# A change to a kernel

A Trainium2 kernel in Tile. Each change is traced through the code before it is run; then its result is given, and at the end why.

## The inputs

From the reference program:

~~~python
D_MODEL = 1024
BATCH = 1
SEQ = 512
DEPTH = 1
MEM_LEN = 256
EPS = 1e-6
SSD_HEADS = 16
SSD_HEAD_DIM = 64
SSD_WIDTH = SSD_HEADS * SSD_HEAD_DIM
SSD_GROUPS = 4
SSD_STATE = 128
CONV_WIDTH = 4
SSD_CHUNK = 128
CONV_CH = SSD_WIDTH + 2 * SSD_GROUPS * SSD_STATE
DA_HEADS = 8
DA_HEAD_DIM = 64
DA_V_DIM = 2 * DA_HEAD_DIM
DA_WIDTH = DA_HEADS * DA_V_DIM
Q_BLOCK = 128
NUM_BUCKETS = 32
MAX_DISTANCE = 128
IN_SIZES = (SSD_WIDTH, CONV_CH, SSD_HEADS, DA_WIDTH, DA_WIDTH, DA_WIDTH)
IN_WIDTH = SSD_WIDTH + CONV_CH + SSD_HEADS + 3 * DA_WIDTH
MIX_WIDTH = SSD_WIDTH + DA_WIDTH
CROSS_HEADS = 4
CROSS_HEAD_DIM = D_MODEL // CROSS_HEADS
D_FF = 2816
kernel_name = 'hymba_ssd_diffattn_macaron_layer'
~~~

The reference program's inputs, by name, type and shape:

~~~text
x: float32 [1, 512, 1024]
mem: float32 [1, 256, 1024]
norm_ffn1_w: float32 [1, 1024]
ffn1_w_in: float32 [1, 1024, 5632]
ffn1_w_out: float32 [1, 2816, 1024]
norm_mix_w: float32 [1, 1024]
w_in_mix: float32 [1, 1024, 6160]
conv_w: float32 [1, 4, 2048]
conv_b: float32 [1, 2048]
dt_bias: float32 [1, 16]
a_log: float32 [1, 16]
d_skip: float32 [1, 16]
ssd_norm_w: float32 [1, 1024]
lambda_q1: float32 [1, 64]
lambda_k1: float32 [1, 64]
lambda_q2: float32 [1, 64]
lambda_k2: float32 [1, 64]
subln_w: float32 [1, 128]
rel_bias: float32 [32, 8]
w_out_mix: float32 [1, 2048, 1024]
norm_cross_w: float32 [1, 1024]
norm_mem_w: float32 [1, 1024]
w_cq: float32 [1, 1024, 1024]
w_ck: float32 [1, 1024, 1024]
w_cv: float32 [1, 1024, 1024]
w_co: float32 [1, 1024, 1024]
norm_ffn2_w: float32 [1, 1024]
ffn2_w_in: float32 [1, 1024, 5632]
ffn2_w_out: float32 [1, 2816, 1024]
norm_final_w: float32 [1024]
~~~

## The kernel

This version passes the check below. Parts that the changes do not touch are left out, as marked.

~~~python
from contextlib import ExitStack, contextmanager
from itertools import chain, islice
import math
import numpy as np
import concourse.bass as bass
import concourse.tile as tile
from concourse import mybir
from concourse.masks import make_identity, make_upper_triangular
F32 = mybir.dt.float32
R32 = mybir.dt.float32r
AF = mybir.ActivationFunctionType
ALU = mybir.AluOpType
AX = mybir.AxisListType
P = 128
T = 512
D = 1024
KT = D // P
NF = 22
MEM = 256
EPS = 1e-6
NPLAIN = 6
THIRDS = ((0, 8), (8, 8), (16, 6))
THIRDS2 = ((0, 6), (6, 8), (14, 8))
NUM_BUCKETS = 32
MAX_DISTANCE = 128
RW = 640
NSLOT = 55
NHALF = 16
LEAD = 4
W = {"h0": 3.4, "hs": 3.3, "hv": 2.08, "hp": 6.75}
W |= {"g0": 8.28, "gc": 0.75, "gx": 0.92, "gb": 2.59, "gs": 0.51, "gt": 2.0, "gd": 6.9, "gy": 0.38, "gq": 11.02, "gn": 6.52}
W |= {"v": 21.8, "c0": 4.97, "cs": 3.0, "ct": 4.82}
SPLIT, AHEAD = 5, 2
MASKED = 8e30
B11, B12, B21, B22 = range(4)
LAMBDA_INIT = 0.8 - 0.6 * math.exp(-0.3 * 0)
C_FFN1, C_MIX, C_CROSS, C_MEM, C_FFN2, C_SSD = (8 * i for i in range(6))
C_CONVB = 48
C_CONVW = 64
C_SUBLN = 128
C_DSKIP = 129
NPAR = 137
class Order:
    def __init__(self):
        self.t = 0.0
        self.dense = []
        self.chains = []
    def add(self, gen):
        self.dense.append(gen)
    def spawn(self, gen, after=0.0):
        self.chains.append([self.t + after, gen])
    def step(self, c):
        try:
            c[0] = self.t + next(c[1])
        except StopIteration:
            self.chains.remove(c)
    def run(self):
        blocked = None
        while self.dense or self.chains:
# ... lines 60 to 65 left out
            if self.dense and blocked is None:
# ... lines 67 to 70 left out
                continue
            c = min(self.chains, key=lambda c: c[0])
            self.t = max(self.t, c[0])
            self.step(c)
def body(tc, a, dbg=None):
# ... lines 76 to 78 left out
    cp = ctx.enter_context(tc.tile_pool(name="cp", bufs=1))
    wp = ctx.enter_context(tc.tile_pool(name="wp", bufs=3))
    sp = ctx.enter_context(tc.tile_pool(name="sp", bufs=NSLOT))
    tiny = ctx.enter_context(tc.tile_pool(name="tiny", bufs=6))
    acc_p = ctx.enter_context(tc.tile_pool(name="accp", bufs=4, space=bass.MemoryType.PSUM))
    aux_p = ctx.enter_context(tc.tile_pool(name="auxp", bufs=4, space=bass.MemoryType.PSUM))
    dram = ctx.enter_context(tc.tile_pool(name="dram", bufs=1, space=bass.MemoryType.DRAM))
    uid = [0]
    def nm(s):
        uid[0] += 1
        return f"{s}_{uid[0]}"
    def s2(s, dt=F32, shape=(P, T)):
        if math.prod(shape[1:]) <= T // 2:
            return sp.tile(list(shape), dt, tag="s1", name=nm(s), bufs=NHALF)
        return sp.tile(list(shape), dt, tag="s2", name=nm(s))
    def s4(s):
        return sp.tile([P, 4, T // 2], F32, tag=s, name=nm(s), bufs=1)
    def small(s, n, bufs=None):
        return tiny.tile([P, n], F32, tag=s, name=nm(s), bufs=bufs)
    def acc(s, shape=(P, T)):
        return acc_p.tile(list(shape), F32, tag="acc", name=nm(s))
    def aux(s, shape=(P, T)):
        return aux_p.tile(list(shape), F32, tag="aux", name=nm(s))
    def dump(name, t):
        if dbg and name in dbg:
            nc.sync.dma_start(dbg[name], t.bitcast(F32) if t.dtype == R32 else t)
    last, start, last_sum, recent, newest, newest_mm = [], [], [], [], [], []
    V, S, G = nc.vector, nc.scalar, nc.gpsimd
    od = Order()
    def mm(out, w, x, start, stop):
        od.t += (1 if w.dtype == R32 else 4) * (x.free_size() + 8) / 2400
        newest_mm[:] = [nc.tensor.matmul(out, w, x, start=start, stop=stop).ins]
    def transpose(out, x):
        od.t += 2 * (P + 8) / 2400
        nc.tensor.transpose(out, x, ident)
    def split_into(hi, lo, src, scale=None):
        if scale is None:
            return (
                S.activation(hi, src, AF.Copy),
                V.tensor_tensor(lo, src, hi.bitcast(F32), ALU.subtract),
            )
        return (
            S.activation(hi, src, AF.Copy, scale=scale),
            V.scalar_tensor_tensor(lo, src, scale, hi.bitcast(F32), ALU.mult, ALU.subtract),
        )
    def split(s, src, scale=None, half=False, n=T):
        if half:
            both = s2(s, R32, (P, 2, T // 2))
            hi, lo = both[:, 0], both[:, 1]
        else:
            hi, lo = s2(s + "h", R32, (P, n)), s2(s + "l", R32, (P, n))
        last[:] = [i.ins for i in split_into(hi, lo, src, scale)]
        return hi, lo
    def load_w(src, n=D):
        raw = wp.tile([P, n], F32, tag="wr", name=nm("wr"), bufs=6)
        nc.sync.dma_start(raw, src)
        hi = wp.tile([P, n], R32, tag="wh", name=nm("wh"))
        lo = wp.tile([P, n], R32, tag="wl", name=nm("wl"))
        with ExitStack() as after:
            for i in start:
                after.enter_context(tc.issue_after(i))
            recent[:] = [i.ins for i in split_into(hi, lo, raw)]
        return hi, lo
    @contextmanager
    def behind(ins):
        with ExitStack() as after:
            for i in ins:
                after.enter_context(tc.issue_after(i))
            yield
    H = T // 2
    S1, S2, S3, S4 = "S1", "S2", "S3", "S4"
    def halves(t):
        return t.rearrange("p (f t) -> p f t", f=2)
    def hl(pair, sl):
        return pair[0][:, sl], pair[1][:, sl]
    def sums_of(b11, b21, b22, b12, pair=None):
        return next(r for r in sums_in_steps(b11, b21, b22, b12, pair) if r)
# ... lines 156 to 169 left out
    def block_sums(k0, gain, blocks):
        fe, fo = s2("fe"), s2("fo")
        V.tensor_scalar(fe, x[k0], par[:, gain + k0 : gain + k0 + 1], None, ALU.mult)
        V.tensor_scalar(fo, x[k0 + 1], par[:, gain + k0 + 1 : gain + k0 + 2], None, ALU.mult)
        return blocks | sums_of(fe[:, :H], fe[:, H:], fo[:, H:], fo[:, :H])
    def of_halves(even, odd):
        lo, hi = slice(0, H), slice(H, T)
        return {"11": hl(even, lo), "12": hl(odd, lo), "22": hl(odd, hi)}
    def add_product(ps, w, xs, which, first, ks=None):
        wh, wl = w
        n = len(xs)
        for f in range(2):
            out = ps[:, f * H : (f + 1) * H]
            for kp in ks or range(n):
                wc = slice((f * n + kp) * P, (f * n + kp + 1) * P)
                xh, xl = xs[kp][which]
                for j, (a_, b_) in enumerate(((wh, xh), (wh, xl), (wl, xh))):
                    od.t += (H + 32) / 2400
                    newest_mm[:] = [nc.tensor.matmul(out, a_[:, wc], b_, start=first and f == 0 and kp == 0 and j == 0, stop=kp == n - 1 and j == 2, skip_group_check=True).ins]
                yield
    def raw_w(src, *more, n=D):
        raw = wp.tile([P, n], F32, tag="wr", name=nm("wr"), bufs=6)
        nc.sync.dma_start(raw, src)
        for m in more:
            last_sum[:] = [G.dma_start(raw, m, accum_op=ALU.add).ins]
        return raw
    def split_w(raw):
        hi = wp.tile([P, raw.shape[1]], R32, tag="wh", name=nm("wh"))
        lo = wp.tile([P, raw.shape[1]], R32, tag="wl", name=nm("wl"))
        newest[:] = [split_into(hi, lo, raw)[0].ins]
        return hi, lo
    def quad(xs, src, ready, fresh=False):
# ... lines 202 to 206 left out
        else:
            t, m3, m2, m7 = raw_w(b12, b11), raw_w(b22), raw_w(b21), raw_w(b12, b22)
            t2 = t4 = t
        a_ps = acc("qa")
        e_ps = acc("qe")
        b_ps = acc("qb")
        w1, w5 = split_w(m1), split_w(t)
        second = list(newest)
# ... lines 215 to 247 left out
    def mm3(ps, w, x, first, last, wc=slice(None), xc=slice(None)):
        (wh, wl), (xh, xl) = w, x
        mm(ps, wh[:, wc], xh[:, xc], first, False)
        mm(ps, wh[:, wc], xl[:, xc], False, False)
        mm(ps, wl[:, wc], xh[:, xc], False, last)
    def proj(ps, w, xs, ks=None):
        n = len(xs)
        for k in ks or range(n):
            mm3(ps, w, xs[k], k == 0, k == n - 1, wc=slice(k * P, (k + 1) * P))
            yield
    par = cp.tile([P, NPAR], F32, name="par")
    nc.sync.dma_start(par, a["par"])
    x, wa = [], []
    for k in range(KT):
        xk = cp.tile([P, T], F32, name=f"x{k}")
# ... lines 263 to 267 left out
    ident = cp.tile([P, P], F32, name="ident")
    make_identity(nc, ident)
    ones = cp.tile([P, P], F32, name="ones")
    V.memset(ones, 1.0)
    ones_r = cp.tile([P, P], R32, name="ones_r")
    S.activation(ones_r, ones, AF.Copy)
    for _ in range(7):
        nc.tensor.matmul(acc("init"), ones_r, ones_r[:, None, :].to_broadcast([P, 4, P]), start=True, stop=True)
    mhalf = cp.tile([P, 4], F32, name="mhalf")
    V.memset(mhalf, -0.5)
    euler = cp.tile([P, 1], F32, name="euler")
    V.memset(euler, math.e)
    tri = cp.tile([P, P], F32, name="tri")
    make_upper_triangular(nc, tri, val=1.0)
    triq = cp.tile([P, P], F32, name="triq")
    make_upper_triangular(nc, triq, val=0.25)
    def inv_rms_cols(ps, nb, scale, eps):
        v = small("nv", nb)
        V.tensor_scalar(v, ps, scale, eps, ALU.mult, ALU.add)
        col = small("ncol", nb, bufs=6)
        G.tensor_tensor(col, v, mhalf[:, :nb], ALU.pow)
        return col
    def row_of(col, nb, first, second):
        ch = tiny.tile([P, nb], R32, tag="ch", name=nm("ch"))
        V.tensor_copy(ch, col)
        cl = small("cl", nb)
        V.tensor_tensor(cl, col, ch.bitcast(F32), ALU.subtract)
        pr = aux("nrow", (P, nb * P))
        for j, (eng, c) in enumerate(((first, ch.bitcast(F32)), (second, cl))):
            diag = s2("ndiag", R32, (P, nb, P))
            eng.tensor_tensor(diag, ident[:, None, :].to_broadcast([P, nb, P]), c[:, :, None].to_broadcast([P, nb, P]), ALU.mult)
            with behind(list(newest_mm)):
                mm(pr, ones_r, diag.rearrange("p a b -> p (a b)"), j == 0, j == 1)
        return pr
    class Stat:
        def __init__(self, n_tok=T):
            self.n = n_tok
            self.acc = None
            self.row = None
        def add(self, xk):
            if self.acc is None:
                self.acc = s2("nacc", shape=(P, self.n))
                S.activation(self.acc, xk, AF.Square)
            else:
                sq = s2("nsq", shape=(P, self.n))
                S.activation(sq, xk, AF.Square)
                V.tensor_tensor(self.acc, self.acc, sq, ALU.add)
        def finish(self, apart=2.5):
            nb = self.n // P
            ps = aux("nps", (P, nb))
            for b in range(nb):
                mm(ps[:, b : b + 1], self.acc[:, b * P : (b + 1) * P], ones[:, 0:1], True, True)
            self.col = inv_rms_cols(ps, nb, 1.0 / D, EPS)
            yield apart
            pr = row_of(self.col, nb, V, V)
            self.row = s2("row", shape=(P, nb * P))
            S.activation(self.row, pr, AF.Copy)
    def make_h(k, c):
        return split("hm", x[k], par[:, c + k : c + k + 1])
    def normed(st, c, dst):
        yield from st.finish()
        hf = {}
        for k in range(KT + 1):
            if k < KT:
                hf[k] = s2("hf")
                V.scalar_tensor_tensor(hf[k], x[k], par[:, c + k : c + k + 1], st.row, ALU.mult, ALU.mult)
            if k > 0:
                dst.append(split("hn", hf.pop(k - 1)))
                yield 1.6
    def gated(pg, pu, row):
        gate = s2("gate")
        V.tensor_tensor(gate, pg, row, ALU.mult)
        th = s2("th")
        S.activation(th, gate, AF.Tanh, scale=0.5)
        V.scalar_tensor_tensor(gate, th, 1.0, gate, ALU.add, ALU.mult)
        if pu is not None:
            V.tensor_tensor(gate, pu, gate, ALU.mult)
        return gate
    def ffn_quads(xs, wq, st, nq, made, places, sums=None, fresh=False):
        for q in range(nq):
# ... lines 348 to 352 left out
            for i in range(2):
                row = st.row[:, None, i * H : (i + 1) * H].to_broadcast([P, 2, H])
                V.tensor_tensor(gate[:, 2 * i : 2 * i + 2], halves(gs[i]), row, ALU.mult)
            S.activation(th, gate, AF.Tanh, scale=0.5)
            V.scalar_tensor_tensor(gate, th, 1.0, gate, ALU.add, ALU.mult)
            for i in range(2):
# ... lines 359 to 361 left out
    def whole_tiles(g):
        def made(th):
            for f in range(2):
                g.append(split("g", th[:, 2 * f : 2 * f + 2].rearrange("p a b -> p (a b)")))
        return made
    BY_TILE = slice(0, None, 2), slice(1, None, 2)
    BY_BLOCK = slice(0, None, 3), slice(1, 3)
    def block_tiles(g, n):
        def steps(th, blocks, apart):
            b11 = [s2("g11" + p_, R32, (P, H)) for p_ in "hl"]
            split_into(*b11, th[:, 0])
            blocks["11"] = tuple(b11)
            yield apart
            for sums in sums_in_steps(*(th[:, i] for i in range(4)), pair=(th[:, 0:2], th[:, 1:3])):
                blocks |= sums or {}
                yield apart
            raw = split("g", th[:, 2:4].rearrange("p a b -> p (a b)"))
            lo, hi = slice(0, H), slice(H, T)
            blocks |= {"22": hl(raw, lo), "12": hl(raw, hi)}
        def made(th):
            g.append({})
            if len(g) < n:
                od.spawn(steps(th, g[-1], 2.9), 2.9)
            else:
                for _ in steps(th, g[-1], 0.0):
                    pass
        return made
    def ffn_first(h, wa):
        ps = [acc("pa"), aux("pa"), acc("pa"), aux("pa")]
        for k in range(KT):
            for n in range(4):
                mm3(ps[n], wa[k], h[k], k == 0, k == KT - 1, wc=slice(n * P, (n + 1) * P))
            yield
        yield ps[0], ps[2]
        yield ps[1], ps[3]
    def ffn1(h, wa, on_final, at_out):
        row4, xs = None, []
        wq, plain = iter(a["f1q"]), a["f1i"]
        for ti, (_, nf) in enumerate(THIRDS):
            g = []
            nq = nf // 2
            if ti == 0:
                for made in ffn_first(h, wa):
                    if made is None:
                        yield
                    else:
                        g.append(split("g", gated(*made, st1.row)))
                row4 = s2("row4")
                V.tensor_scalar(row4, st1.row, 0.25, None, ALU.mult)
                for n in range(NPLAIN - 2):
                    xs.append(block_sums(2 * n, C_FFN1, of_halves(h[2 * n], h[2 * n + 1])))
                    pg, pu = acc("pg"), acc("pu")
                    yield from proj(pg, load_w(plain[n][0]), h)
                    yield from proj(pu, load_w(plain[n][1]), h)
                    g.append(split("g", gated(pg, pu, st1.row)))
                nq -= NPLAIN // 2
            yield from ffn_quads(xs, wq, st1, nq, whole_tiles(g), BY_TILE)
            at_out(ti)
            for o in range(KT):
                po = acc("po")
                yield from proj(po, load_w(a[f"f1o{ti}"][o], nf * P), g)
                upd = s2("upd")
                V.tensor_tensor(upd, po, row4, ALU.mult)
                V.tensor_tensor(x[o], x[o], upd, ALU.add)
                if ti == len(THIRDS) - 1:
                    on_final(o)
    st1 = Stat()
    h1, wa_s = [], []
    for k in range(KT):
        h1.append(make_h(k, C_FFN1))
        wa_s.append(split("wa", wa[k]))
    start.extend(last)
    with tc.issue_after(start[0]):
        for k in range(KT):
            st1.add(x[k])
    st_mix, h = Stat(), []
    def beside(ti):
        if ti == 1:
            od.spawn(prepare())
            od.spawn(memory_norm())
        elif ti == 2:
            od.spawn(memory_prep(hm))
    def fin1(o):
        st_mix.add(x[o])
        if o == KT - 1:
            od.spawn(normed(st_mix, C_MIX, h), 3.0)
            od.spawn(block_sums_in_dram(), 60.0)
    od.spawn(st1.finish(), 18.0)
    od.add(ffn1(h1, wa_s, fin1, beside))
    nlam = cp.tile([P, 1], F32, name="nlam")
    wsub = cp.tile([P, 1], F32, name="wsub")
    dskh = cp.tile([P, 8], F32, name="dskh")
    rel_d = dram.tile([8, RW], F32, name="rel_d")
    rel_z = dram.tile([8, P, RW + 1], F32, name="rel_z")
    def prepare():
        lamv = cp.tile([P, 4, 64], F32, name="lamv")
        yield 0.0
        nc.sync.dma_start(lamv, a["lam"].partition_broadcast(P))
        lamp = small("lamp", 64, bufs=2)
        lsum = small("lsum", 2, bufs=1)
        for j in range(2):
            V.tensor_tensor(lamp, lamv[:, 2 * j, :], lamv[:, 2 * j + 1, :], ALU.mult)
            V.reduce_sum(lsum[:, j : j + 1], lamp, axis=AX.X)
        lexp = small("lexp", 2, bufs=1)
        G.tensor_tensor(lexp, euler[:, 0:1].to_broadcast([P, 2]), lsum, ALU.pow)
        V.tensor_tensor(nlam, lexp[:, 1:2], lexp[:, 0:1], ALU.subtract)
        V.tensor_scalar(nlam, nlam, -LAMBDA_INIT, None, ALU.add)
        V.tensor_scalar(wsub, par[:, C_SUBLN : C_SUBLN + 1], 1.0 - LAMBDA_INIT, None, ALU.mult)
        V.tensor_scalar(dskh, par[:, C_DSKIP : C_DSKIP + 8], 0.5, None, ALU.mult)
        rel_sb = s2("rel_sb", shape=(NUM_BUCKETS, 8))
        nc.sync.dma_start(rel_sb, a["rel_bias"])
        hot = [s2("hot", shape=(NUM_BUCKETS, H)) for _ in range(2)]
        for i in range(2):
            nc.sync.dma_start(hot[i], a["hot"][:, i * H : (i + 1) * H])
        rel_far = s2("rel_far", shape=(8, RW - T))
        V.memset(rel_far, MASKED)
        nc.gpsimd.dma_start(rel_d[:, T:], rel_far)
        yield 7.5
        prel = aux("prel", (8, T))
        for i in range(2):
            mm(prel[:, i * H : (i + 1) * H], rel_sb, hot[i], True, True)
        for i in range(2):
            S.activation(hot[i][:8], prel[:, i * H : (i + 1) * H], AF.Copy, scale=-8.0)
            nc.gpsimd.dma_start(rel_d[:, i * H : (i + 1) * H], hot[i][:8])
        nc.gpsimd.dma_start(rel_z[:, :, :RW], rel_d[:, None, :].to_broadcast([8, P, RW]))
    def bc_c(t):
        return t[:, None, :].to_broadcast([P, 4, 16])
    def flat(t):
        return t.rearrange("p a b -> p (a b)")
    def col64(s):
        return cp.tile([P, 4, 16], F32, name=s)
    cum, cdec, dend, dth = col64("cum"), col64("cdec"), col64("dend"), col64("dth")
    cum_d = dram.tile([16, T], F32, name="cum_d")
    def steps_dense():
        wdt = s2("wdt", shape=(P, KT, 16))
        nc.sync.dma_start(wdt, a["wdt"])
        wdts = s2("wdts", R32, (P, KT, 2, 16))
        S.activation(wdts[:, :, 0, :], wdt, AF.Copy)
        V.tensor_tensor(wdts[:, :, 1, :], wdt, wdts[:, :, 0, :].bitcast(F32), ALU.subtract)
        pdt = acc("pdt", (32, T))
        for k in range(KT):
            for j in range(2):
                mm(pdt, wdts[:, k].rearrange("p a b -> p (a b)"), h[k][j], k == 0 and j == 0, k == KT - 1 and j == 1)
            yield
        od.spawn(steps(pdt), 0.0)
    def steps(pdt):
        dtf = s2("dtf", shape=(32, T))
        S.activation(dtf, pdt, AF.Copy)
        ii = s2("ii", shape=(32, 16))
        nc.gpsimd.dma_start(ii, a["ii"])
        hb = s2("hb", shape=(P, 2, 16))
        nc.gpsimd.dma_start(hb, a["hb"].partition_broadcast(P))
        yield 4.5
        pdk = aux("pdk", (P, 4, 16))
        for c in range(4):
            mm(pdk[:, c, :], dtf[:, c * P : (c + 1) * P], ii, True, True)
        dtr, dta, dtz, dte, dtp, la = (s2("dt", shape=(P, 4, 16)) for _ in range(6))
        V.tensor_tensor(dtr, pdk, bc_c(hb[:, 0]), ALU.add)
        S.activation(dta, dtr, AF.Abs)
        S.activation(dte, dta, AF.Exp, scale=-1.0)
        V.tensor_scalar(dtz, dte, 2.0, None, ALU.add)
        V.reciprocal(dtz, dtz)
        V.tensor_tensor(dtz, dtz, dte, ALU.mult)
        V.tensor_tensor(dte, dtz, dtz, ALU.mult)
        V.tensor_scalar(dtp, dte, 1.0 / 19, None, ALU.mult)
        for n in range(17, 2, -2):
            V.scalar_tensor_tensor(dtp, dtp, 1.0 / n, dte, ALU.add, ALU.mult)
        V.scalar_tensor_tensor(dtp, dtp, 1.0, dtz, ALU.add, ALU.mult)
        V.tensor_scalar(dtr, dtr, 0.0, None, ALU.max)
        V.scalar_tensor_tensor(dtr, dtp, 2.0, dtr, ALU.mult, ALU.add)
        dump("dt", dtr)
        ea = small("ea", 16, bufs=1)
        G.tensor_tensor(ea, euler[:, 0:1].to_broadcast([P, 16]), hb[:, 1], ALU.pow)
        V.scalar_tensor_tensor(la, dtr, -1.0, bc_c(ea), ALU.mult, ALU.mult)
        V.tensor_scalar(dth, dtr, 0.5, None, ALU.mult)
        yield 7.5
        pcum = aux("pcum", (P, 2, 64))
        mm(pcum[:, 0], tri, flat(la), True, True)
        mm(pcum[:, 1], ones, flat(la), True, True)
        V.tensor_copy(flat(cum), pcum[:, 0])
        V.tensor_tensor(flat(dend), pcum[:, 1], flat(cum), ALU.subtract)
        S.activation(flat(cdec), pcum[:, 1], AF.Exp)
        S.activation(dend, dend, AF.Exp)
        V.tensor_scalar(dend, dend, 0.5, None, ALU.mult)
        yield 1.5
        pct = aux("pct", (64, P))
        ct_h = s2("ct_h", shape=(P, 16, 4))
        V.tensor_copy(ct_h, cum.rearrange("p c h -> p h c"))
        transpose(pct, flat(ct_h))
        ct_sb = s2("ct_sb", shape=(64, P))
        V.tensor_copy(ct_sb, pct)
        nc.gpsimd.dma_start(cum_d.rearrange("h (c t) -> (h c) t", t=P), ct_sb)
        for j in range(2):
            decays(0, j)
        dump("cum", cum)
    ya = [None] * 8
    vs = {}
    def values(hg):
        if hg == 0:
            yield lambda: len(h) == KT
        ps = [acc("pv") for _ in range(4)]
        for k2 in range(KT // 2):
            wh, wl = load_w(a["wv"][hg, k2])
            for k in (2 * k2, 2 * k2 + 1):
                wc = slice((k % 2) * T, (k % 2 + 1) * T)
                for t in range(4):
                    mm3(ps[t], h[k], (wh, wl), k == 0, k == KT - 1, wc=slice(t * P, (t + 1) * P), xc=wc)
                    yield
        vs[hg] = [split("v", p) for p in ps]
    def queries_keys(hd):
        pq = acc("pq")
        yield from proj(pq, load_w(a["wq"][hd]), h)
        q = split("q", pq, -1.0)
        bias = s2("bias")
        S.dma_start(bias, bass.AP(rel_z.tensor, rel_z.offset + hd * P * (RW + 1) + P - 1, [[RW, P], [1, T]]))
        pk = acc("pk")
        yield from proj(pk, load_w(a["wk"][hd]), h)
        kq = split("k", pk)
        od.spawn(head(hd, q, kq, bias), W["h0"] + (W["v"] if hd % 4 == 0 else 0.0))
    def head(hd, q, kq, bias):
        es, w0, w1 = {}, {}, {}
        sm = [small("sm", 4) for _ in range(2)]
        def scores(i):
            n = P * (i + 1)
            ps = [aux("ps") for _ in range(2)]
            for j, (u, w) in enumerate(((0, 0), (0, 1), (1, 0))):
                for c in range(2):
                    pc = slice(64 * c, 64 * c + 64)
                    mm(ps[c][:, :n], q[u][pc, i * P : (i + 1) * P], kq[w][pc, :n], j == 0, j == 2)
            es[i] = []
            for c in range(2):
                ec = s2("ec", shape=(P, n))
                mn = small("mn", 1, bufs=8)
                V.tensor_tensor_reduce(out=ec[:, :n], in0=ps[c][:, :n], in1=bias[:, T - n :], scale=0.125, scalar=3e38, op0=ALU.add, op1=ALU.min, accum_out=mn)
                S.activation(ec[:, :n], ec[:, :n], AF.Exp, bias=mn, scale=-1.0, accum_out=sm[c][:, i : i + 1])
                es[i].append(ec)
        def combine(i):
            n = P * (i + 1)
            e = es[i]
            rc = small("rc", 1)
            V.reciprocal(rc, sm[1][:, i : i + 1])
            rl = small("rl", 1)
            V.scalar_tensor_tensor(rl, sm[0][:, i : i + 1], nlam, rc, ALU.mult, ALU.mult)
            V.scalar_tensor_tensor(e[0][:, :n], e[1][:, :n], rl, e[0][:, :n], ALU.mult, ALU.add)
            e.pop()
        def turn(j):
            n = P * (4 - j)
            pt = aux("pt")
            for i in range(j, 4):
                transpose(pt[:, (i - j) * P : (i - j + 1) * P], es[i][0][:, j * P : (j + 1) * P])
            if n <= T // 2:
                both = s2("wt", R32, (P, 2, n))
                w0[j], w1[j] = both[:, 0], both[:, 1]
            else:
                w0[j], w1[j] = s2("wt", R32, (P, n)), s2("wt", R32, (P, n))
            split_into(w0[j], w1[j], pt[:, :n])
        for s in range(6):
            if s < 4:
                scores(3 - s)
            if 1 <= s < 5:
                combine(4 - s)
            if s >= 2:
                turn(5 - s)
            yield W["hs"]
        es.clear()
        while hd // 4 not in vs:
            yield 1.0
        v = vs[hd // 4]
        hs = slice((hd % 4) * P, (hd % 4 + 1) * P)
        po = aux("po")
        for j in range(4):
            mm3(po[:, j * P :], v[j], (w0[j], w1[j]), j == 0, j == 3, wc=hs)
        w0.clear()
        w1.clear()
        of = s2("of")
        S.activation(of, po, AF.Copy)
        yield W["hv"]
        pt = aux("ptk")
        for b in range(4):
            transpose(pt[:, b * P : (b + 1) * P], of[:, b * P : (b + 1) * P])
        ss = small("ss", 4)
        junk = s2("junk", shape=(P, P))
        for b in range(4):
            S.activation(junk, pt[:, b * P : (b + 1) * P], AF.Square, accum_out=ss[:, b : b + 1])
        ev = small("ev", 4)
        V.scalar_tensor_tensor(ev, sm[0], EPS, sm[0], ALU.mult, ALU.mult)
        V.scalar_tensor_tensor(ev, ss, 1.0 / P, ev, ALU.mult, ALU.add)
        rr = small("rr", 4)
        G.tensor_tensor(rr, ev, mhalf, ALU.pow)
        on = s2("on", shape=(P, 4, P))
        V.tensor_tensor(on, pt.rearrange("p (a b) -> p a b", b=P), rr[:, :, None].to_broadcast([P, 4, P]), ALU.mult)
        yield W["hp"]
        pt = aux("pot")
        for b in range(4):
            transpose(pt[:, b * P : (b + 1) * P], on[:, b])
        ya[hd] = split("ya", pt, wsub)
        dump(f"ya_{hd}", ya[hd][0])
    def out_attn(hg, o0, o1, prep=False):
        if prep:
            od.spawn(memory_prep(hm2, 1.5), 4.0)
        yield lambda: all(y is not None for y in ya[4 * hg : 4 * hg + 4])
        heads = ya[4 * hg : 4 * hg + 4]
        for o in range(o0, o1):
            po = acc("pm")
            yield from proj(po, load_w(a["woa"][hg, o], 4 * P), heads)
            V.tensor_tensor(x[o], x[o], po, ALU.add)
        if o1 == KT:
            ya[4 * hg : 4 * hg + 4] = [None] * 4
    def silu2(src):
        th = s2("th2")
        S.activation(th, src, AF.Tanh, scale=0.5)
        V.scalar_tensor_tensor(th, th, 1.0, src, ALU.add, ALU.mult)
        return th
    def xbc_tile(n, dst):
        ps = acc("pxbc")
        yield from proj(ps, load_w(a["wxbc"][n]), h)
        y = s2("conv")
        cw = C_CONVW + 4 * n
        S.activation(y, ps, AF.Identity, bias=par[:, C_CONVB + n : C_CONVB + n + 1], scale=par[:, cw + 3 : cw + 4])
        for j in (2, 1, 0):
            d = 3 - j
            V.scalar_tensor_tensor(y[:, d:], ps[:, : T - d], par[:, cw + j : cw + j + 1], y[:, d:], ALU.mult, ALU.add)
        dst.append(silu2(y))
    ys = [None] * 8
    def group_dense(g):
        bc, xs, zs = [], [], []
        yield from xbc_tile(8 + g, bc)
        yield from xbc_tile(12 + g, bc)
        for j in range(2):
            yield from xbc_tile(2 * g + j, xs)
        od.spawn(group(g, bc[0], bc[1], xs, zs), W["g0"])
        for j in range(2):
            ps = acc("pz")
            yield from proj(ps, load_w(a["wz"][2 * g + j]), h)
            zs.append(silu2(ps))
    rows_of = {}
    def decays(g, j):
        rows_of[g, j], both = [], s4(("gate", "th")[j])
        for hh in range(2):
            r = both[:, 2 * hh : 2 * hh + 2].rearrange("p a (b c) -> p (a b) c", c=P)
            S.dma_start(r.rearrange("p a b -> p (a b)"), cum_d[4 * g + 2 * j + hh : 4 * g + 2 * j + hh + 1].to_broadcast([P, T]))
            rows_of[g, j].append(r)
    def group(g, bt, ct, xs, zs):
        hsl = slice(4 * g, 4 * g + 4)
        def by_head(t):
            return t.rearrange("p c (h e) -> p c h e", e=64)
        pcb = aux("pcb", (P, 4, P))
        for c in range(4):
            mm(pcb[:, c], bt[:, c * P : (c + 1) * P], ct[:, c * P : (c + 1) * P], True, True)
        cbm = s2("cbm", shape=(P, 4, P))
        V.tensor_tensor(cbm, pcb, triq[:, None, :].to_broadcast([P, 4, P]), ALU.mult)
        yield W["gc"]
        xdt, xde = [], []
        for c2 in range(2):
            pt = aux("pxt", (P, 2, 256))
            for c in range(2):
                for j in range(2):
                    transpose(pt[:, c, j * P : (j + 1) * P], xs[j][:, (2 * c2 + c) * P : (2 * c2 + c + 1) * P])
            xd = s2("xdt", shape=(P, 2, 256))
            V.tensor_tensor(by_head(xd), by_head(pt), dth[:, 2 * c2 : 2 * c2 + 2, hsl, None].to_broadcast([P, 2, 4, 64]), ALU.mult)
            nc2 = 2 - c2
            xe = s2("xde", shape=(P, nc2, 256))
            V.tensor_tensor(by_head(xe), by_head(xd[:, :nc2]), dend[:, 2 * c2 : 2 * c2 + nc2, hsl, None].to_broadcast([P, nc2, 4, 64]), ALU.mult)
            xdt.append(xd)
            xde.append(xe)
            yield W["gx"]
        pb = aux("pbt", (P, 3, P))
        for c in range(3):
            transpose(pb[:, c], bt[:, c * P : (c + 1) * P])
        btk = s2("btk", shape=(P, 3, P))
        S.activation(btk, pb, AF.Copy)
        yield W["gb"]
        st = []
        for c in range(3):
            pst = aux("pst", (P, 256))
            mm(pst, btk[:, c], xde[c // 2][:, c % 2], True, True)
            sc = s2("st", shape=(P, 256))
            if c == 0:
                S.activation(sc, pst, AF.Copy)
            else:
                V.tensor_tensor(
                    sc.rearrange("p (h e) -> p h e", e=64),
                    st[-1].rearrange("p (h e) -> p h e", e=64),
                    cdec[:, c, hsl, None].to_broadcast([P, 4, 64]),
                    ALU.mult,
                )
                V.tensor_tensor(sc, pst, sc, ALU.add)
            st.append(sc)
            if c < 2:
                yield W["gs"]
        yz = []
        for j in range(2):
            rs = rows_of.pop((g, j))
            py = aux("py")
            e2 = s2("e2")
            for hh in range(2):
                hd = 4 * g + 2 * j + hh
                pp = slice(64 * hh, 64 * hh + 64)
                r = rs[hh]
                S.activation(e2[pp], r[pp].rearrange("p a b -> p (a b)"), AF.Exp)
                for c in range(4):
                    S.activation(r[:, c], r[:, c], AF.Relu, bias=cum[:, c, hd : hd + 1], scale=-1.0)
                S.activation(r, r, AF.Exp, scale=-1.0)
                V.tensor_tensor(r, r, cbm, ALU.mult)
            yield W["gd"] + (W["gt"] if j == 0 else 0.0)
            pf = aux("pf")
            with behind(list(newest_mm)):
                for c in range(1, 4):
                    mm(pf[:, c * P : (c + 1) * P], st[c - 1][:, j * P : (j + 1) * P], ct[:, c * P : (c + 1) * P], True, True)
                for c in range(4):
                    for hh in range(2):
                        pp = slice(64 * hh, 64 * hh + 64)
                        mm(py[pp, c * P : (c + 1) * P], xdt[c // 2][:, c % 2, (2 * j + hh) * 64 : (2 * j + hh + 1) * 64], rs[hh][:, c], True, True)
            if g < 3:
                decays(g + 1, j)
            dsk = dskh[:, 2 * g + j : 2 * g + j + 1]
            V.scalar_tensor_tensor(e2[:, P:], pf[:, P:], 0.5, e2[:, P:], ALU.mult, ALU.mult)
            y = s2("y")
            V.scalar_tensor_tensor(y, xs[j], dsk, py, ALU.mult, ALU.add)
            V.tensor_tensor(y[:, P:], y[:, P:], e2[:, P:], ALU.add)
            dump(f"y_{2*g+j}", y)
            yz.append(y)
            yield W["gy"]
        while len(zs) < 2:
            yield 1.0
        sq = []
        for j in range(2):
            V.tensor_tensor(yz[j], yz[j], zs[j], ALU.mult)
            q_ = s2("ysq")
            S.activation(q_, yz[j], AF.Square)
            sq.append(q_)
        G.tensor_tensor(sq[0], sq[0], sq[1], ALU.add)
        yield W["gq"]
        pn = aux("pn", (P, 4))
        for b in range(4):
            mm(pn[:, b : b + 1], sq[0][:, b * P : (b + 1) * P], ones[:, 0:1], True, True)
        rr = inv_rms_cols(pn, 4, 1.0 / (4 * 256), EPS)
        rh = small("rh", 4)
        V.tensor_scalar(rh, rr, 0.5, None, ALU.mult)
        yield W["gn"]
        pr = row_of(rh, 4, G, G)
        for j in range(2):
            n = 2 * g + j
            V.scalar_tensor_tensor(yz[j], yz[j], par[:, C_SSD + n : C_SSD + n + 1], pr, ALU.mult, ALU.mult)
            ys[n] = split("ys", yz[j])
            dump(f"ys_{n}", ys[n][0])
    st_mem = Stat(MEM)
    ck, cv = [], []
    def memory_tile(k):
        mk = s2("mem", shape=(P, MEM))
        nc.sync.dma_start(mk, a["memT"][k])
        return mk
    def memory_norm():
        mem = [memory_tile(k) for k in range(KT)]
        for mk in mem:
            yield 1.25
            with behind(recent):
                st_mem.add(mk)
        yield 3.0
        yield from st_mem.finish(42.0)
    def memory_prep(dst, apart=2.0):
        mem = [memory_tile(k) for k in range(KT)]
        for k, mk in enumerate(mem):
            with behind(recent):
                dst.append(split("hm", mk, par[:, C_MEM + k : C_MEM + k + 1], True))
            yield apart
    def memory_keys():
        pairs = []
        for n in range(0, KT, 2):
            ps = (aux, acc)[n // 4]("pck", (P, 2, MEM))
            for j in range(2):
                yield from proj(ps[:, j], load_w(a["wck"][n + j]), hm)
            pairs.append(ps)
        hm.clear()
        od.spawn(keys_apart(pairs), 1.0)
        yield lambda: len(h) == KT
    def keys_apart(pairs):
        for ps in pairs:
            kf = s2("ckf", shape=(P, 2, MEM))
            V.tensor_tensor(kf, ps, st_mem.row[:, None, :].to_broadcast([P, 2, MEM]), ALU.mult)
            hi, lo = (s2("ck", R32, (P, 2, MEM)) for _ in range(2))
            split_into(hi, lo, kf)
            ck.extend((hi[:, j], lo[:, j]) for j in range(2))
            yield 2.5
    def memory_values():
        pv = [[acc("pcv") for _ in range(2)] for _ in range(2)]
        def part(k, w, tb, n):
            mm3(pv[tb][n], hm2[k], w, k == 0, k == KT - 1, wc=slice(tb * P, (tb + 1) * P), xc=slice(n * T, (n + 1) * T))
        banks = [(tb, n) for tb in range(2) for n in range(2)]
        for k in range(KT - 2):
            w = load_w(a["wcv"][k])
            for tb, n in banks:
                part(k, w, tb, n)
                yield
        ws = [load_w(a["wcv"][k]) for k in range(KT - 2, KT)]
        for tb, n in banks:
            for j in range(2):
                part(KT - 2 + j, ws[j], tb, n)
                yield
            if n == 0:
# ... lines 862 to 864 left out
    def out_proj(src, wts, ready, update, ahead=AHEAD):
        ps = [acc("pm") for _ in range(ahead)]
        ws = [load_w(wts[o]) for o in range(ahead)]
        yield lambda: all(s is not None for s in src[:6])
# ... lines 869 to 874 left out
        for o in range(ahead, KT):
            po = acc("pm")
            yield from proj(po, load_w(wts[o]), src)
            update(o, po)
    st_c, h_c = Stat(), []
    def upd_c(o, po):
        V.tensor_tensor(x[o], x[o], po, ALU.add)
        h_c.append(make_h(o, C_CROSS))
        st_c.add(x[o])
        dump(f"x2_{o}", x[o])
        if o == KT - 1:
            h.clear()
            od.spawn(st_c.finish(), 3.0)
# ... lines 888 to 908 left out
    def cross_dense(hd):
        ps = [acc("pcq") for _ in range(2)]
        for j in range(2):
            yield from proj(ps[j], load_w(a["wcq"][2 * hd + j]), h_c)
        q = []
        for j in range(2):
            qf = s2("cqf")
            V.tensor_tensor(qf, ps[j], st_c.row, ALU.mult)
            q.append(split("cq", qf, 0.0625))
        od.spawn(cross(hd, q), W["c0"])
    def cross(hd, q):
        pth = [None, None]
        es = [None, None]
        for s in range(3):
            if s < 2:
                ps = aux("pcs", (P, 2, MEM))
                for i in range(2):
                    for j in range(2):
# ... lines 927 to 932 left out
                for i in range(2):
                    S.activation(e[:, i], ps[:, i], AF.Exp, bias=mx[:, i : i + 1], accum_out=sm[:, i : i + 1])
                rc = small("crc", 2)
                V.reciprocal(rc, sm)
# ... lines 937 to 939 left out
            if s > 0:
                e = es[s - 1]
                pt = aux("cpt", (P, 2, 2 * P))
                for kb in range(2):
                    for i in range(2):
# ... lines 945 to 947 left out
        for j in range(2):
            po = aux("pco")
            f = 2 * hd + j
            for i2 in range(2):
# ... lines 952 to 955 left out
    def upd_2(o, po):
# ... lines 957 to 967 left out
        if o == 4:
            od.spawn((0.5 for _ in turn(0)), 1.0)
        if o == KT - 1:
            od.spawn(st_2.finish(8.0), 5.0)
    for hd in range(4):
        od.add(cross_dense(hd))
    od.add(out_proj(oc, a["wco"], lambda: all(y is not None for y in oc), upd_2))
    def turn(n):
        pt = [aux("pxf") for _ in range(4)]
        for j in range(4):
            for tb in range(4):
                transpose(pt[tb][:, j * P : (j + 1) * P], x[4 * n + j][:, tb * P : (tb + 1) * P])
        for tb in range(4):
            S.activation(x[4 * n + tb], pt[tb], AF.Copy)
            yield
    isum = [[dram.tile([P, D], F32, name=f"isum{g}{t}") for t in range(2)] for g in range(NF // 2)]
    wsum = [[dram.tile([P, nf // 2 * T], F32, name=f"wsum{c}{t}") for t in range(4)] for c, (_, nf) in enumerate(THIRDS2)]
    def block_sums_in_dram():
        jobs = []
        for c, (f0, nf) in enumerate(THIRDS2):
# ... lines 988 to 991 left out
            for t, (to, more) in enumerate(((blocks[B12], blocks[B11]), (blocks[B12], blocks[B22]), (blocks[B22], sums[0]), (blocks[B21], sums[2]))):
                for k in range(0, nf // 2 * T, D):
                    ks = slice(k, min(k + D, nf // 2 * T))
                    jobs.append((sums[t][:, ks], to[:, ks], more[:, ks]))
        for n in range(len(jobs) + LEAD):
# ... lines 997 to 1003 left out
    def out_blocks(c, g, col4, ncol4, last):
        blocks = a[f"f2b{c}"]
        n = len(g)
        parts = [(k, min(k + 2, n)) for k in range(0, n, 2)]
        def fetch(of, part):
            raw = wp.tile([P, (part[1] - part[0]) * T], F32, tag="wr", name=nm("wr"), bufs=6)
            nc.sync.dma_start(raw, of[:, part[0] * T : part[1] * T])
            return raw
        def weights(of, part, raw=None):
            raw = raw or fetch(of, part)
            w = raw.shape[1]
            hi = wp.tile([P, w], R32, tag="wh", name=nm("wh"))
            lo = wp.tile([P, w], R32, tag="wl", name=nm("wl"))
            split_into(hi, lo, raw)
            return hi, lo
        def some(ps, w, which, part, t, first):
            ts = slice(t * P, (t + 1) * P)
            for k in range(*part):
                (wh, wl), (gh, gl) = w, g[k][which]
                ws = slice((k - part[0]) * T, (k - part[0] + 1) * T)
                for j, (a_, b_) in enumerate(((gh, wh), (gl, wh), (gh, wl))):
                    od.t += (T + 8) / 2400
                    newest_mm[:] = [nc.tensor.matmul(ps, a_[:, ts], b_[:, ws], start=first and k == 0 and j == 0, stop=k == n - 1 and j == 2, skip_group_check=True).ins]
                yield
        def product(ps, of, which, first=False):
            for part in parts:
                w = weights(of, part)
                for t in range(2):
                    yield from some(ps[t], w, which, part, t, first)
        def update(tb, half_, src, sign=1, done=True):
            col = (col4 if sign > 0 else ncol4)[:, tb : tb + 1]
            V.scalar_tensor_tensor(x[4 * half_ + tb], src, col, x[4 * half_ + tb], ALU.mult, ALU.add)
            if last is not None and done:
                last[0](tb, half_)
        bank = [acc, aux]
        a_ps = [bank[t]("oa") for t in range(2)]
        e_ps = [bank[t]("oe") for t in range(2)]
# ... lines 1041 to 1043 left out
        sums = wsum[c]
        both = [product(a_ps, blocks[B11], "11", True), product(e_ps, sums[0], S1, True)]
        for _ in parts:
# ... lines 1047 to 1078 left out
    def at_last(parts, blocks, sums, e_ps, b_ps, fetch, weights, some, update, store):
        first, second = parts
        s4, t4 = ([fetch(of, part) for part in parts] for of in (blocks[B22], sums[3]))
        ws = [weights(None, part, raw) for part, raw in zip(parts, s4)]
        wt = [weights(None, first, t4[0])]
        for w, part in zip(ws, parts):
            yield from some(e_ps[0], w, S4, part, 0, False)
        update(0, 1, e_ps[0])
        yield from some(e_ps[1], ws[0], S4, first, 1, False)
# ... lines 1088 to 1091 left out
        for t in range(2):
            for w, part in zip(wt, parts):
                yield from some(b_ps[t], w, "22", part, t, False)
            update(2 + t, 0, b_ps[t])
            store(1 + t)
        store(3)
    def ffn2():
# ... lines 1099 to 1101 left out
        def norm(tb, n):
            xt, ss, junk = x[4 * n + tb], small("fss", 1), s2("junk")
            S.activation(junk, xt, AF.Square, accum_out=ss)
            v = small("fv", 1, bufs=6)
            if tb not in sq:
# ... lines 1107 to 1115 left out
        def store(tb):
            rr = root[tb]
            S.activation(x[tb], x[tb], AF.Copy, scale=rr)
            V.tensor_scalar(x[4 + tb], x[4 + tb], rr, None, ALU.mult)
            nc.sync.dma_start(a["out"][tb][:, T:], x[4 + tb])
            (nc.sync if tb < 3 else S).dma_start(a["out"][tb][:, :T], x[tb])
        for c, (_, nf) in enumerate(THIRDS2):
# ... lines 1123 to 1134 left out
            yield from out_blocks(c, g, col4, ncol4, (norm, store) if at_end else None)
    od.add(turn(1))
    od.add(ffn2())
    od.run()
    ctx.close()
def rel_buckets():
    n = np.arange(T - 1, -1, -1)
    max_exact = NUM_BUCKETS // 2
    nf = np.maximum(n, 1).astype(np.float32)
    large = max_exact + (
        np.log(nf / np.float32(max_exact)) / np.float32(math.log(MAX_DISTANCE / max_exact)) * np.float32(NUM_BUCKETS - max_exact)
    ).astype(np.int32)
    bucket = np.where(n < max_exact, n, np.minimum(large, NUM_BUCKETS - 1))
    return (np.arange(NUM_BUCKETS)[:, None] == bucket[None, :]).astype(np.float32)
def layout(i):
    def tiles(w):
        k, n = w.shape
        return np.ascontiguousarray(w.reshape(k // P, P, n // P, P).transpose(2, 1, 0, 3).reshape(n // P, P, k))
    def cols(v):
        return v.reshape(-1, P).T
# ... lines 1155 to 1157 left out
    for n, s in (("1", "ffn1"), ("2", "ffn2")):
# ... lines 1159 to 1168 left out
        for t, (f0, nf) in enumerate(THIRDS if n == "1" else THIRDS2):
            part = wo[f0 * P : (f0 + nf) * P]
            if n == "1":
                d[f"f1o{t}"] = tiles(part)
            else:
                part = part.reshape(nf // 2, 2, P, 2, T).transpose(1, 3, 2, 0, 4)
                d[f"f2b{t}"] = np.ascontiguousarray(part).reshape(4, P, nf // 2 * T)
    wm = i["w_in_mix"][0]
    d["wz"] = tiles(wm[:, 0:1024])
# ... lines 1178 to 1203 left out
def kernel(**inputs):
# ... lines 1205 to 1208 left out
    for name, v in layout({k: np.asarray(v) for k, v in inputs.items()}).items():
        arrays[f"in_{name}"] = v
        aps[name] = nc.dram_tensor(f"in_{name}", v.shape, mybir.dt.from_np(v.dtype), kind="ExternalInput").ap()
    aps["out"] = nc.dram_tensor("out", (4, P, D), F32, kind="ExternalOutput").ap()
# ... lines 1213 to 1217 left out
~~~

## The check

Each version is built for the chip and then run in the instruction-level simulator with its race detector on. The run must end, and the outputs must be finite and agree with the reference within bounds. A version can fail by a data race, a semaphore race, a deadlock, NaN or inf, wrong values, a read of memory that it has not written, or a refusal by the build. The simulator fills memory that was never written with NaN and refuses most reads of bytes that still belong to an earlier tile. Tile gives a tile its slot at its first write; tiles of one tag take their slots in the order in which the code first writes them, while other ready work may be reordered; a deadlock over slots is found when the kernel is built.

## Change 1, to the kernel above

~~~diff
--- before.py
+++ after.py
@@ -581,18 +581,19 @@
     def head(hd, q, kq, bias):
         es, w0, w1 = {}, {}, {}
         sm = [small("sm", 4) for _ in range(2)]
-        def scores(i):
+        def scores(i, ps):
             n = P * (i + 1)
-            ps = [aux("ps") for _ in range(2)]
             for j, (u, w) in enumerate(((0, 0), (0, 1), (1, 0))):
                 for c in range(2):
                     pc = slice(64 * c, 64 * c + 64)
-                    mm(ps[c][:, :n], q[u][pc, i * P : (i + 1) * P], kq[w][pc, :n], j == 0, j == 2)
+                    mm(ps[c], q[u][pc, i * P : (i + 1) * P], kq[w][pc, :n], j == 0, j == 2)
+        def exps(i, ps):
+            n = P * (i + 1)
             es[i] = []
             for c in range(2):
                 ec = s2("ec", shape=(P, n))
                 mn = small("mn", 1, bufs=8)
-                V.tensor_tensor_reduce(out=ec[:, :n], in0=ps[c][:, :n], in1=bias[:, T - n :], scale=0.125, scalar=3e38, op0=ALU.add, op1=ALU.min, accum_out=mn)
+                V.tensor_tensor_reduce(out=ec[:, :n], in0=ps[c], in1=bias[:, T - n :], scale=0.125, scalar=3e38, op0=ALU.add, op1=ALU.min, accum_out=mn)
                 S.activation(ec[:, :n], ec[:, :n], AF.Exp, bias=mn, scale=-1.0, accum_out=sm[c][:, i : i + 1])
                 es[i].append(ec)
         def combine(i):
@@ -615,14 +616,25 @@
             else:
                 w0[j], w1[j] = s2("wt", R32, (P, n)), s2("wt", R32, (P, n))
             split_into(w0[j], w1[j], pt[:, :n])
-        for s in range(6):
-            if s < 4:
-                scores(3 - s)
-            if 1 <= s < 5:
-                combine(4 - s)
-            if s >= 2:
-                turn(5 - s)
+        pa, pb = ([aux("ps") for _ in range(2)] for _ in range(2))
+        scores(3, pa)
+        exps(3, pa)
+        yield W["hs"]
+        pc = [acc("ps", (P, 2 * P)) for _ in range(2)]
+        part = {2: [p[:, P:] for p in pb], 1: pc, 0: [p[:, :P] for p in pb]}
+        for i in (2, 1, 0):
+            scores(i, part[i])
+        combine(3)
+        exps(2, part[2])
+        yield W["hs"]
+        for i in (2, 1, 0):
+            combine(i)
+            turn(i + 1)
+            if i:
+                exps(i - 1, part[i - 1])
             yield W["hs"]
+        turn(0)
+        yield W["hs"]
         es.clear()
         while hd // 4 not in vs:
             yield 1.0
~~~

### Trace

1. Hunks in order.
 - `scores(i, ps)`: no longer allocates. It writes the whole AP passed in, tag `aux` or `acc`.
 - `exps(i, ps)`: a new function holding the old reduce and Exp, with `in0=ps[c]`.
 - Driver: `pa` and `pb` are four `aux` tiles of [128,512], and `pc` is two `acc` tiles of [128,256]. `part` maps i=2 to `pb[:, P:]`, i=1 to `pc`, i=0 to `pb[:, :P]`. The loop over `s` becomes an explicit sequence with six yields.

2. Shapes. For i=3, n=512 and `pa` is 512 wide. For i=2, n=384 and `p[:, P:]` is 512-128=384. For i=1, n=256 and `pc` is 256 wide. For i=0, n=128 and `p[:, :P]` is 128. The moving operand `kq[w][pc, :n]` gives the same n each time, and `bias[:, T - n :]` and `ec[:, :n]` match. The reduce has one PSUM tensor input and one SBUF tensor input, as before. Each region stays within a 2 KiB bank.

3. Names. Does the outer `pc` list clash with `pc = slice(64 * c, 64 * c + 64)`? The slice is assigned inside `scores`, so it is local there. The outer list is built before `part` and read only through `part`. The generator expression unpacks into exactly two lists.

4. Order of `es`, `combine` and `turn`.
 - First step: `exps(3)`.
 - Second step: `combine(3)`, then `exps(2)`.
 - i=2: `combine(2)`, `turn(3)` reads es[3], then `exps(1)`.
 - i=1: `combine(1)`, `turn(2)` reads es[2] and es[3], then `exps(0)`.
 - i=0: `combine(0)`, `turn(1)` reads es[1..3].
 - Last: `turn(0)` reads es[0..3].
 Each `combine(i)` follows the `exps(i)` of an earlier step, so `sm[c][:, i]` is written first. `turn(j)` needs every es[i>=j] combined, and that holds. The yield count is six, as before.

5. Accumulation bits in `pb`. Scores(2) runs j=0,1,2 on columns 128..511 of both banks, then scores(0) starts with `j == 0` on columns 0..127. That start clears the bits of the whole bank. Does it spoil group 2? The Trainium skill's PSUM page says only bits are cleared, not data, and matmuls complete in program order. Group 2 has already had its j=2. Could the scheduler put scores(0) j=0 between group 2's matmuls? All the operands are the q and kq splits that scores(3) already used in full, and Tile keeps two TensorE instructions on one bank of a tile in queue order, so no group 0 matmul goes ahead of a group 2 one in the same bank. The sums survive.

6. Row tiles. c=0 contracts partitions 0..63 and c=1 contracts 64..127, which are different row tiles. These two row tiles writing one bank with nothing ordering them would collide. `part[2][0]` and `part[0][0]` both lie in `pb[0]`, both from c=0, and index 1 is all c=1. `pc[0]` and `pc[1]` are separate banks. No bank sees two row tiles.

7. Engine against engine in one bank. `exps(2)` reads `pb[:, P:]` on Vector, while scores(0) writes `pb[:, :P]` on TensorE. The columns are disjoint but the bank is the same, which on the chip is a collision if simultaneous. Both are views of one tile, and the framework serialises two engines on the same bank within a tensor, so `exps(2)` waits for scores(0). The later `exps(0)` only reads, on the same Vector queue.

8. `aux` slots, four of them. `pa` is written at scores(3), and its last access is `exps(3)` before the yield. `pb` is first written a step later and held until `exps(0)`, across two yields. Meanwhile `turn(3)` and `turn(2)` each need one slot, and two remain. Does `pa` stay held because the generator still names it? In `group`, `pcb`, `pt`, `pb` and `pst` are all still named when `py` and `pf` are written, six names over four slots, and that code builds. So a live name does not hold a slot.

9. Can two heads hold `pb` together? That would leave no slot for `pt`. The s1-tag `wt` of `turn(3)` would then block the s1-tag `ec` of `exps(1)`, which is a cycle. Heads are spawned after `queries_keys`, which is 2 x 24 matmuls of 520/2400 us, or 10.4 us. `pb` is held from about 6.7 to 13.3 us after spawn, a length of 6.6 us. Head 0 is delayed by 25.2 us and, if only `values` and head 1's projections come between, head 1 starts 9.4 us after it. The windows stay apart. `group` holds `aux` tiles only within a step (`py` and `pf` together are two), which fits beside `pb`.

10. `memory_keys` holds two `aux` tiles over dense work. With `pb` that makes four. It ends with `yield lambda: len(h) == KT`, before the mix projections can use h, and `keys_apart` drains the two `aux` pairs at 1.0 and 3.5 us. The first head needs a full `queries_keys` first, so the holdings do not meet.

11. `acc` slots, four of them, newly taken by a chain. `pc` is written about 6.7 us after spawn and read at 10.0 us. `queries_keys` uses `pq` and `pk`, which with `pc` makes four at most. `values` holds all four `pv` for 32 x 0.65 = 20.8 us. A head with hd % 4 == 0 is delayed by `W["v"]`=21.8, which points to `values` following that head's projections. Such a head writes `pc` near 28.5 us. The head before it writes `pc` at 6.7 us and reads it at 10.0 us, before the next 10.4 us of projections end. A small overlap only stalls: `pv` can still finish, and its s2 tiles are not yet behind the `wt` of `turn(1)`.

12. The same question for `memory_values`, with four `pcv` for about 20 us. If a head wrote `pc` inside it, `exps(1)` would wait for `pcv`, `turn(1)`'s s2-tag `wt` would wait for `exps(1)`, and any s2 tile evacuating `pcv` would queue behind that: a cycle. `memory_values` needs `hm2`, whose preparation `out_attn(..., prep=True)` spawns. The `od.add` order of these pieces is not printed, nor is the evacuation, so no overlap can be shown. With the hg=1 call every head would already be done.

13. SBUF slots. `ec` and `wt` are allocated at nearly the same steps as before. In the i=2 and i=1 steps the s1 `wt` now precedes the s1 `ec`, with no added live tile. `mn` (8 bufs) and `sm` are unchanged in number.

14. Weighing. Shapes, order, accumulation bits, row tiles and bank sharing all hold. The riskiest new access is scores(1) writing `pc` in the `acc` pool, where `values` or `memory_values` can hold all four banks; the delay `W["v"] if hd % 4 == 0` closes it for `values`. The residual risk is a slot deadlock from the unseen dense order. The forecast is a pass.

Verdict before the run: it passes the check (chance of passing: 69 in 100).

### Result

The version passed the check. It also gave the right result on a Trainium2 chip.

## Why change 1 passed

A near version failed with a data race:

~~~text
PsumBankConflict: PSUM bank conflict (core 0): PE WRITE(ps_727_4276) and the earlier PE WRITE(ps_727_4276) both use PSUM bank 5, partitions 0-31, and nothing orders them: the earlier instruction is PE instruction #2572 and engine PE is only synchronized with PE instructions through #2552. PSUM collision: two Tensor Engine matmuls from different row tiles (stationary operands at SBUF partitions 0 and 64, tiling mode 64x128) write the same PSUM bank quadrant (partitions 0-127 and 0-127) without ordering. The PE array runs different row tiles of one tiling mode concurrently; on trn2 this is NRT error 1004 (PSUM_COLLISION) at 4 or more fp32 columns per matmul and silently wrong sums at 1-2 colum [cut]
~~~

From that version to this one:

~~~diff
--- before.py
+++ after.py
@@ -621,6 +621,6 @@
         exps(3, pa)
         yield W["hs"]
-        pc = aux("ps")
-        part = {2: [p[:, P:] for p in pb], 1: [pc[:, : 2 * P], pc[:, 2 * P :]], 0: [p[:, :P] for p in pb]}
+        pc = [acc("ps", (P, 2 * P)) for _ in range(2)]
+        part = {2: [p[:, P:] for p in pb], 1: pc, 0: [p[:, :P] for p in pb]}
         for i in (2, 1, 0):
             scores(i, part[i])
~~~

The easiest break is two row tiles in one PSUM bank. In `scores`, `q[u][pc, ...]` puts c=0 at SBUF partitions 0..63 and c=1 at 64..127, and the two are issued alternately with nothing between them.

The near version wrote both halves of i=1 into one `aux("ps")`: `pc[:, : 2 * P]` for c=0 and `pc[:, 2 * P :]` for c=1. Its message names that fault: both writes are to ps_727_4276 in bank 5, stationary operands at partitions 0 and 64, unordered. Disjoint columns do not help. Rule, from the message and the Trainium skill's PSUM page: different row tiles of one tiling mode may not write one bank quadrant at once, and queue order between two matmuls does not prevent it.

Here `pc = [acc("ps", (P, 2 * P)) for _ in range(2)]` gives each c its own tile, and a PSUM tile is padded to a bank. `pb` does share banks, but by i: `[p[:, P:] for p in pb]` and `[p[:, :P] for p in pb]` keep index 0 for c=0 and index 1 for c=1.

In `pb`, the start of scores(0) clears only bits after group 2 has its three matmuls, so the sums stay. `exps(2)` comes after scores(0) on the same tile, and Tile orders the two engines by bank.

The trace in hindsight. The forecast was right. Step 6 decided it: no bank gets both row tiles, which is what the near version broke. Steps 5 and 7 close bit clearing and Vector against TensorE in `pb`.

Step 5 is false in "that scores(3) already used in full": for q it read only columns 384..511 (`i * P : (i + 1) * P` with i=3); kq was read at all 512. The conclusion stands, as Tile keeps two TensorE instructions on one bank of a tile in queue order.

Step 13 is false for the i=1 step: `turn(2)` has n=256, so its `both` tile is (P, 2, 256), 512 elements per partition, and takes tag s2. Only in the i=2 step does an s1 `wt` precede the s1 `ec`. No live tile is added either way.

Recounted and right: 10.4, 6.7, 13.3, 25.2, 28.5 and 20.8 us.

Steps 9 to 12 rested on a guessed dense order, step 12 also on left-out `memory_values` lines. The build settles their slot deadlock doubts; the chip's right result agrees with steps 5 and 7.

To carry over. When score tiles of the two 64-partition halves of a head are packed into shared PSUM banks, list for each bank the SBUF start partition of every stationary operand that writes it; matmuls from partitions 0 and 64 with nothing ordering them need separate tiles, even at disjoint columns.
